# A change to a kernel

A Trainium2 kernel in Tile. Each change is traced through the code before it is run; then its result is given, and at the end why.

## The inputs

From the reference program:

~~~python
D_MODEL = 1024
BATCH = 1
SEQ = 2048
DEPTH = 1
GRID_W = 64
HEAD_DIM = 64
ATTN_WIDTH = D_MODEL // 2
N_HEADS = ATTN_WIDTH // HEAD_DIM
N_KV_HEADS = max(1, N_HEADS // 4)
KV_WIDTH = N_KV_HEADS * HEAD_DIM
CONV_CH = D_MODEL - ATTN_WIDTH
CONV_GROUPS = 8
CONV_GROUP_DIM = CONV_CH // CONV_GROUPS
MIX_WIDTH = ATTN_WIDTH + CONV_CH
IN_COLS = ATTN_WIDTH + 2 * KV_WIDTH + 2 * CONV_CH
CONV_WIDTH = 31
FFN_CONV_WIDTH = 3
D_FF = (11 * D_MODEL // 4 + 127) // 128 * 128
ROPE_THETA = 10000.0
ROPE_FREQS = HEAD_DIM // 4
Q_BLOCK = 128
EPS = 1e-6
ALPHA = (2.0 * DEPTH) ** 0.25
BETA = (8.0 * DEPTH) ** -0.25
kernel_name = "hybrid_attn_conformer_convffn_deepnorm_adaln"
_first_inputs = setup_inputs
_narrow_inputs = setup_inputs
~~~

The reference program's inputs, by name, type and shape:

~~~text
x: float32 [1, 2048, 1024]
c: float32 [1, 1024]
w_ada: float32 [1, 1024, 6144]
b_ada: float32 [1, 6144]
w_in: float32 [1, 1024, 1792]
q_norm_g: float32 [1, 64]
k_norm_g: float32 [1, 64]
conv_dw_w: float32 [1, 31, 512]
conv_dw_b: float32 [1, 512]
conv_ln_g: float32 [1, 512]
conv_ln_b: float32 [1, 512]
w_conv_pw2: float32 [1, 512, 512]
attn_out_g: float32 [1, 8, 64]
conv_out_g: float32 [1, 8, 64]
w_o: float32 [1, 1024, 1024]
ln1_g: float32 [1, 1024]
ln1_b: float32 [1, 1024]
w_up: float32 [1, 1024, 5632]
ffn_dw_w: float32 [1, 3, 5632]
ffn_dw_b: float32 [1, 5632]
w_down: float32 [1, 2816, 1024]
ln2_g: float32 [1, 1024]
ln2_b: float32 [1, 1024]
~~~

## The kernel

This version passes the check below. Parts that the changes do not touch are left out, as marked.

~~~python
from contextlib import ExitStack
import numpy as np
import concourse.bass as bass
import concourse.tile as tile
from concourse import mybir
from concourse._compat import with_exitstack
from concourse.masks import make_identity
F32 = mybir.dt.float32
F32R = mybir.dt.float32r
AF = mybir.ActivationFunctionType
ALU = mybir.AluOpType
AX = mybir.AxisListType.X
PSUM = bass.MemoryType.PSUM
DRAM = bass.MemoryType.DRAM
P = 128
D = 1024
S = 2048
NT = 16
KD = D // P
NH = 8
HD = 64
DFF = 2816
NJ = DFF // P
CW = 31
EPS = 1e-6
ALPHA = 2.0 ** 0.25
@with_exitstack
def layer_kernel(ctx, tc, x, cT, w_ada, b_ada, w_in, qg2, kg2, rope, conv_t, cmask, mmask,
                 conv_b, conv_ln_g, conv_ln_b, w_pw2, attn_g, conv_g, w_o, ln1, w_up,
                 dw_w, dw_b, w_down, ln2, out, upto=99, dbg=None):
    nc = tc.nc
    V, A, G, T, SY = nc.vector, nc.scalar, nc.gpsimd, nc.tensor, nc.sync
    dbg = dbg or {}
    x_v = x.rearrange("(h b r s) d -> h r s b d", h=2, b=64, r=8)
    out_v = out.rearrange("(h b r s) d -> h r s b d", h=2, b=64, r=8)
    def pool(es, name, side="left", space=None):
        kw = dict(space=space) if space is not None else dict(side=side)
        return es.enter_context(tc.tile_pool(name=name, bufs=1, reuse_waits="tile", **kw))
    const = pool(ctx, "const")
    dram = ctx.enter_context(tc.tile_pool(name="dram", bufs=1, space=DRAM))
    q_d = dram.tile([NT, P, 512], F32, name="q_d")
    h_d = dram.tile([NT, P, 512], F32, name="h_d")
    mix_d = dram.tile([KD, P, S], F32, name="mix_d")
    mod_d = dram.tile([4, D], F32, name="mod_d")
    x1_d = dram.tile([NT, P, D], F32, name="x1_d")
    u_d = dram.tile([2, 2, 2, P, 4, 512], F32, name="u_d")
    t_d = dram.tile([2, 4, P, 4, 512], F32, name="t_d")
    g_d = dram.tile([NJ, P, S], F32, name="g_d")
    ident = const.tile([P, P], F32, name="ident")
    make_identity(nc, ident)
    ones = const.tile([P, P], F32, name="ones")
    V.memset(ones, 1.0)
    blk = const.tile([P, 2], F32, name="blk")
# ... lines 54 to 56 left out
    mhalf = const.tile([P, 32], F32, name="mhalf")
    V.memset(mhalf, -0.5)
    agc = const.tile([P, 4], F32, name="agc")
    cgc = const.tile([P, 4], F32, name="cgc")
    clg = const.tile([P, 4], F32, name="clg")
    clb = const.tile([P, 4], F32, name="clb")
    gf = const.tile([P, 2 * NJ], F32, name="gf")
    psx = ExitStack()
    psp = pool(psx, "psp", space=PSUM)
    def bank():
        return psp.tile([P, 512], F32, name="b", bufs=8)
    def load_rows(t, s):
        for i in range(2):
            SY.dma_start(t[i * 64:(i + 1) * 64], x_v[s // 8, s % 8, i])
    def rstd_of(pl, var, n, tag):
        t = pl.tile([P, n], F32, name=tag + "_e", bufs=3)
        V.tensor_scalar(t, var, EPS, None, op0=ALU.add)
        r = pl.tile([P, n], F32, name=tag + "_r", bufs=3)
        G.tensor_tensor(r, t, mhalf[:, 0:n], op=ALU.pow)
        return r
    def ln_stats(pl, src, tag):
        n = src.shape[-1] // 512
        st = pl.tile([P, n, 6], F32, name=tag + "_st", bufs=3)
        for i in range(n):
            V.bn_stats(st[:, i, :], src[:, i * 512:(i + 1) * 512])
        mv = pl.tile([P, 2], F32, name=tag + "_mv", bufs=3)
        V.bn_aggr(mv, st)
        return mv[:, 0:1], rstd_of(pl, mv[:, 1:2], 1, tag)
    def affine(dst, src, mu, r, g, b):
        V.scalar_tensor_tensor(dst, src, mu, g, op0=ALU.subtract, op1=ALU.mult)
        V.scalar_tensor_tensor(dst, dst, r, b, op0=ALU.mult, op1=ALU.add)
    def affine3(pl, dst, src, mu, r, g, b, tag):
        nm = pl.tile([P, 1], F32, name=tag + "_n", bufs=3)
        G.tensor_scalar(nm, mu, r, -1.0, op0=ALU.mult, op1=ALU.mult)
        A.activation(dst, src, AF.Identity, scale=r, bias=nm)
        G.tensor_tensor(dst, dst, g, op=ALU.mult)
        V.tensor_tensor(dst, dst, b, op=ALU.add)
    def mm3(ps, wh, wl, mh, ml, first, last):
        T.matmul(ps, lhsT=wh, rhs=mh, start=first, stop=False)
        T.matmul(ps, lhsT=wh, rhs=ml, start=False, stop=False)
        T.matmul(ps, lhsT=wl, rhs=mh, start=False, stop=last)
    def split(hi, lo, src, eh=None, el=None):
        if eh is None:
            A.activation(hi, src, AF.Copy)
        else:
            eh.tensor_scalar(hi, src, 1.0, 0.0, op0=ALU.mult, op1=ALU.add)
        (el or V).tensor_tensor(lo, src, hi.bitcast(F32), op=ALU.subtract)
    def transpose4(src, w=P):
        ps = bank()
        for i in range(4):
            T.transpose(ps[:, i * P:(i + 1) * P], src(i), ident)
        return ps
    kv = ExitStack()
    kvp = pool(kv, "kvp")
    K1 = kvp.tile([P, 2, S], F32R, name="K1")
    vt = kvp.tile([P, NT, P], F32, name="vt")
    units = [(p, c) for c in range(4) for p in range(4)]
    prep0 = []
    mmk = kvp.tile([P, 2, 4], F32, name="mmk")
    SY.dma_start(mmk[64:72], mmask)
    def drain(gen, n=None):
        while n is None or n > 0:
            if next(gen, "end") == "end":
                return
            n = None if n is None else n - 1
    def unit_prep(pl, p, c, res):
        g = p // 2
        mm = pl.tile([P, 8, 4], F32, name="mm", bufs=2)
        mz = pl.tile([P, 72], F32, name="mz", bufs=2)
        V.memset(mz, 0.0)
        qd = []
        for h in range(2):
            t = pl.tile([P, 4, 2, 64], F32, name="qd", bufs=3)
# ... lines 130 to 134 left out
        for h in range(2):
            ps = transpose4(lambda i: qd[h][:, i].rearrange("p a d -> p (a d)"))
            q1 = pl.tile([P, 512], F32R, name="q1%d" % h, bufs=2)
            q2 = pl.tile([P, 512], F32R, name="q2%d" % h, bufs=2)
# ... lines 139 to 161 left out
    with ExitStack() as ph:
# ... lines 163 to 168 left out
        chunks = {"kv": (512, 256), "q": (0, 512), "g": (1280, 512), "a": (768, 512)}
        def alloc_w(pl, *names):
            for n in names:
                wih[n] = pl.tile([P, KD, chunks[n][1]], F32R, name="wh_" + n)
                wil[n] = pl.tile([P, KD, chunks[n][1]], F32R, name="wl_" + n)
        alloc_w(wi, "kv", "q")
        alloc_w(wi2, "g", "a")
        qgt = wks.tile([P, 2, 64], F32, name="qgt")
        kgt = wks.tile([P, 2, 64], F32, name="kgt")
        cs = wks.tile([P, KD], F32, name="cs")
        row_h = wks.tile([P, D], F32, name="row_h")
        row_s = wks.tile([P, D], F32, name="row_s")
        ste = ExitStack()
        st = pool(ste, "st")
        def t4k(shape=(P, D), stage=False):
            if stage:
                return st.tile(list(shape), F32, name="stage", bufs=10)
            return wks.tile(list(shape), F32, name="x", bufs=3)
        c_sb = wks.tile([P, KD], F32, name="c_sb")
        SY.dma_start(c_sb, cT)
        A.activation(cs, c_sb, AF.Silu)
        def load_x(s):
            xt = t4k()
            load_rows(xt, s)
            return xt
        def load_w(n, stage=False):
            c0, w = chunks[n]
            kk = D // w
            for k in range(0, KD, kk):
                raw = t4k((P, kk, w), stage)
                SY.dma_start(raw, w_in[k * P:(k + kk) * P, c0:c0 + w].rearrange("(k p) c -> p k c", p=P))
                split(wih[n][:, k:k + kk, :], wil[n][:, k:k + kk, :], raw)
        def ada_row(v):
            r = t4k(stage=True)
            SY.dma_start(r[0:1, :], b_ada[0:1, v * D:(v + 1) * D])
            return r
        csb = st.tile([P, KD, P], F32, name="csb")
# ... lines 206 to 208 left out
        acc = row_s
# ... lines 210 to 222 left out
        b1 = ada_row(1)
# ... lines 224 to 234 left out
        def ada_later():
            for i, v in enumerate((2, 3, 4, 5)):
                for h in range(2):
                    c0 = v * D + h * 512
                    acc = wk.tile([P, 512], F32, name="acc", bufs=1)
                    for k in range(KD):
                        raw = wk.tile([P, 512], F32, name="ar", bufs=3)
# ... lines 242 to 247 left out
                    br = wk.tile([P, 512], F32, name="ar", bufs=3)
# ... lines 249 to 261 left out
        def prep(s, xt=None):
            xt = xt if xt is not None else load_x(s)
            mu, r = ln_stats(wk, xt, "ln0")
            affine(xt, xt, mu, r, row_s, row_h)
            uh = wk.tile([P, KD, P], F32R, name="uh", bufs=3)
            ul = wk.tile([P, KD, P], F32R, name="ul", bufs=3)
            for hf in range(2):
                ps = transpose4(lambda i: xt[:, (hf * 4 + i) * P:(hf * 4 + i + 1) * P])
                pv = ps.rearrange("p (k t) -> p k t", t=P)
                split(uh[:, hf * 4:(hf + 1) * 4, :], ul[:, hf * 4:(hf + 1) * 4, :], pv)
            return uh, ul
        def proj(u, n):
            w = chunks[n][1]
            ps = bank()
            for k in range(KD):
                mm3(ps[:, 0:w], u[0][:, k, :], u[1][:, k, :], wih[n][:, k, :], wil[n][:, k, :],
                    k == 0, k == KD - 1)
            return ps
        def rms_rope(ps, n, gt, dst, tag):
            pv = ps.rearrange("p (h d) -> p h d", d=64)
            sq = wk.tile([P, n, 64], F32, name=tag + "a", tag="qa", bufs=1)
            A.activation(sq, pv, AF.Square)
            ss = wk.tile([P, n], F32, name=tag + "ss", bufs=2)
            V.tensor_reduce(ss, sq, axis=AX, op=ALU.add)
            V.tensor_scalar(ss, ss, 1.0 / 64, EPS, op0=ALU.mult, op1=ALU.add)
            r = wk.tile([P, n], F32, name=tag + "rst", bufs=2)
            G.tensor_tensor(r, ss, mhalf[:, 0:n], op=ALU.pow)
            qn = wk.tile([P, n, 64], F32, name=tag + "n", tag="qn", bufs=1)
            V.tensor_tensor(qn, pv, r.unsqueeze(2).broadcast_to([P, n, 64]), op=ALU.mult)
            t1 = wk.tile([P, n, 64], F32, name=tag + "b", tag="qa", bufs=1)
# ... lines 292 to 299 left out
        def keys(s, u):
            rt = wk.tile([P, 2, 64], F32, name="rt", bufs=2)
            SY.dma_start(rt, rope[:, s, :, :])
            gq = wk.tile([P, 2, 64], F32, name="gq", bufs=4)
            gk = wk.tile([P, 2, 64], F32, name="gk", bufs=2)
            G.tensor_tensor(gq, rt, qgt, op=ALU.mult)
            G.tensor_tensor(gk, rt, kgt, op=ALU.mult)
            ps = proj(u, "kv")
            A.activation(vt[:, s, :], ps[:, 128:256], AF.Copy)
            kr = wk.tile([P, 2, 64], F32, name="kr", bufs=2)
            rms_rope(ps[:, 0:128], 2, gk, kr, "k")
            return gq, kr
        def keys_end(s, kr):
            kp = bank()[:, 0:2 * P].rearrange("p (g t) -> p g t", g=2)
            for g in range(2):
                kd = wk.tile([P, 2, 64], F32, name="kd", bufs=2)
                G.tensor_scalar(kd, kr[:, g:g + 1, :].broadcast_to([P, 2, 64]), 1.0, 0.0,
                                op0=ALU.mult, op1=ALU.add)
                T.transpose(kp[:, g, :], kd.rearrange("p a d -> p (a d)"), ident)
            dst = K1[:, :, s * P:(s + 1) * P]
            A.activation(dst, kp, AF.Copy)
            V.tensor_tensor(dst[64:128], kp[64:128], dst[64:128].bitcast(F32), op=ALU.subtract)
        def queries(s, u, gq):
            ps = proj(u, "q")
            qr = wk.tile([P, 8, 64], F32, name="qr", tag="qr", bufs=3)
            rms_rope(ps, 8, gq, qr, "q")
            SY.dma_start(q_d[s], qr.rearrange("p h d -> p (h d)"))
        def glu(s, u):
            pg = proj(u, "g")
            yield
            sg = wk.tile([P, 512], F32, name="sg", tag="qr", bufs=3)
            A.activation(sg, pg, AF.Sigmoid)
            pa = proj(u, "a")
            V.tensor_tensor(sg, pa, sg, op=ALU.mult)
            SY.dma_start(h_d[s], sg)
            yield
# ... lines 336 to 338 left out
        wk = pool(ph, "wkA")
# ... lines 340 to 344 left out
        bg = ada_later()
# ... lines 346 to 389 left out
    ph = ExitStack()
    at = pool(ph, "at")
    wk = pool(ph, "wkB")
    K2 = at.tile([P, 2, S], F32R, name="K2")
# ... lines 394 to 397 left out
    def rescale(pl, o, gain, r):
        rb = pl.tile([P, 4, 2, 64], F32, name="rb", bufs=1)
        A.activation(rb, r.rearrange("p (i h) -> p i h", h=2).unsqueeze(3).broadcast_to([P, 4, 2, 64]), AF.Copy)
        ps = transpose4(lambda i: rb[:, i].rearrange("p h d -> p (h d)"))
        V.scalar_tensor_tensor(o, o, gain, ps, op0=ALU.mult, op1=ALU.mult)
    def unit_end(p, c, po, lp, ld):
        o = wk.tile([P, 512], F32, name="o", bufs=2)
        A.activation(o, po, AF.Copy)
        V.tensor_tensor(lp, lp, ld, op=ALU.add)
        osq = wk.tile([P, 512], F32, name="osq", bufs=1)
        A.activation(osq, o, AF.Square)
        ls = wk.tile([P, 8], F32, name="ls", bufs=2)
        yield
        yield
        pl = bank()
        for i in range(2):
            T.matmul(pl[i * 64:(i + 1) * 64, :], lhsT=ones[:, 0:64], rhs=lp[:, i, :], start=True, stop=True)
        l2 = wk.tile([P, 512], F32, name="l2", bufs=1)
        A.activation(l2, pl, AF.Square, scale=EPS ** 0.5)
        V.tensor_tensor(osq, osq, l2, op=ALU.add)
        yield
        yield
        st = bank()
# ... lines 421 to 424 left out
        for _ in range(5):
# ... lines 426 to 429 left out
    def unit_main(p, c, q, step, pvs):
# ... lines 431 to 433 left out
        lp = wk.tile([P, 2, 512], F32, name="lp", bufs=1)
        ld = wk.tile([P, 2, 512], F32, name="ld", bufs=1)
        first = {}
        for kt in range(NT):
            k1 = K1[:, g, kt * P:(kt + 1) * P]
            k2 = K2[0:72, g, kt * P:(kt + 1) * P]
            pr = wk.tile([P, 2, 512], F32, name="pr", bufs=5)
# ... lines 441 to 448 left out
            def pv(kt=kt, pr=pr):
                for i in range(2):
                    T.matmul(po[i * 64:(i + 1) * 64, :], lhsT=vt[:, kt, g * 64:(g + 1) * 64],
                             rhs=pr[:, i, :], start=kt == 0, stop=kt == NT - 1)
                if kt == NT - 1:
                    ends.append(unit_end(p, c, po, lp, ld))
# ... lines 455 to 466 left out
    rows = {}
    wrx = ExitStack()
    mixes = {}
    def load_wo():
        wr = pool(wrx, "wr", "right")
        wp = pool(wox, "wpC", "right")
        g1 = wp.tile([P, D], F32, name="row_g1")
        SY.dma_start(g1, mod_d[0:1].broadcast_to([P, D]))
        for k in range(KD):
            raw = wp.tile([P, D], F32, name="rw", bufs=1)
            SY.dma_start(raw, w_o[k * P:(k + 1) * P, :])
            woh.append(wp.tile([P, D], F32R, name="woh%d" % k))
            wol.append(wp.tile([P, D], F32R, name="wol%d" % k))
# ... lines 480 to 485 left out
        def load_mix(t):
            raw = wp.tile([P, KD, P], F32, name="mr", bufs=1)
            SY.dma_start(raw, mix_d[:, :, t * P:(t + 1) * P].rearrange("k p t -> p k t"))
            mh = wp.tile([P, KD, P], F32R, name="mh", bufs=2)
            ml = wp.tile([P, KD, P], F32R, name="ml", bufs=2)
            split(mh, ml, raw, None, G)
            mixes[t] = mh, ml
        mixes["load"] = load_mix
        mixes["raw"] = [wr.tile([P, KD, P], F32, name="wr%d" % i) for i in range(2)]
# ... lines 495 to 497 left out
    def conv_work():
        ce = ExitStack()
        cv = pool(ce, "cv", "right")
        cm = cv.tile([P, 8], F32, name="cm")
        SY.dma_start(cm, cmask)
        cb = cv.tile([P, 512], F32, name="cb")
        SY.dma_start(cb, conv_b.broadcast_to([P, 512]))
        hc = cv.tile([P, NT, 512], F32, name="hc")
# ... lines 506 to 511 left out
        def front(g4):
            ct = c1.tile([P, 4, 48], F32, name="ct", bufs=2)
            SY.dma_start(ct, conv_t[:, g4 * 4:(g4 + 1) * 4, :])
            hT = c1.tile([P, 4, 130], F32, name="hT", bufs=2)
            G.memset(hT[:, :, 0:1], 0.0)
            G.memset(hT[:, :, 129:130], 0.0)
            hg = c1.tile([P, 4, NT, 8], F32, name="hg", bufs=2)
            A.activation(hg.rearrange("p g s c -> p s g c"),
                         hc[:, :, g4 * 32:(g4 + 1) * 32].rearrange("p s (g c) -> p s g c", c=8), AF.Copy)
            tz = c1.tile([P, 4, 48, 8], F32, name="tz", bufs=2)
# ... lines 522 to 524 left out
            return hT, hg, tz
        def mid(hT, hg, tz):
            pq = transpose4(lambda i: hg[:, i].rearrange("p s c -> p (s c)"))
            A.activation(hT[:, :, 1:129], pq.rearrange("p (g b) -> p g b", g=4), AF.Copy)
# ... lines 529 to 555 left out
        pwh = c2.tile([P, 4, 512], F32R, name="pwh")
        pwl = c2.tile([P, 4, 512], F32R, name="pwl")
        for k in range(4):
            raw = c2.tile([P, 512], F32, name="raw", bufs=1)
# ... lines 560 to 562 left out
        for c in range(4):
            yh = c2.tile([P, 4, 512], F32R, name="yh", bufs=1)
            yl = c2.tile([P, 4, 512], F32R, name="yl", bufs=1)
            y = c2.tile([P, 4, 512], F32, name="y", bufs=1)
# ... lines 567 to 575 left out
            for k in range(4):
                th = c2.tile([P, 512], F32, name="th", bufs=2)
# ... lines 578 to 582 left out
            ot = c2.tile([P, 4, 512], F32, name="ot", bufs=1)
            rs = c2.tile([P, 4, 8], F32, name="rs", bufs=1)
            for m in range(4):
# ... lines 586 to 592 left out
                osq = c2.tile([P, 512], F32, name="cq", bufs=1)
# ... lines 594 to 620 left out
    def start_prep(i):
        if i < len(units):
            res = []
            gen = unit_prep(wk, *units[i], res)
            next(gen)
            preps.append((gen, res))
# ... lines 627 to 629 left out
    pvs = []
    def step():
        for e in list(ends):
            if next(e, "end") == "end":
                ends.remove(e)
        if preps:
            drain(preps[0][0], 2 if state["n"] % 3 == 0 else 1)
        if state["unit"] > 0:
            drain(conv, 1)
        state["n"] += 1
# ... lines 640 to 650 left out
    def out_mm(t):
        res = []
        mh, ml = mixes.pop(t)
        for n in range(2):
            sl = slice(n * 512, (n + 1) * 512)
            ps = bank()
            for k in range(KD):
                mm3(ps, mh[:, k, :], ml[:, k, :], woh[k][:, sl], wol[k][:, sl], k == 0, k == KD - 1)
                for e in list(ends):
                    next(e, None)
            res.append(ps)
        return res
    pend = [out_mm(0), out_mm(1)]
    for e in ends:
        drain(e)
    ph.close()
    kv.close()
    if upto < 2:
        SY.dma_start(dbg["mix_d"], mix_d)
        wox.close()
        wrx.close()
        psx.close()
        return
    b1x = ExitStack()
    b2x = ExitStack()
    b1 = pool(b1x, "b1")
    md = b1.tile([P, 2, KD], F32, name="md")
    dww = b1.tile([P, 3, 2 * NJ], F32, name="dww")
    dwb = b1.tile([P, 2 * NJ], F32, name="dwb")
    hs0 = b1.tile([P, 2 * NJ], F32, name="hs0")
    hs1 = b1.tile([P, 2 * NJ], F32, name="hs1")
    ys = b1.tile([P, 2 * NJ], F32, name="ys")
    ops = {}
    opools = {}
    def refill(i, h, pl, eng=None):
        bp, n = (b1, 6) if i < 3 else (opools["b2"], 8)
        o3 = [bp.tile([P, 3, 512], F32R, name="o3", bufs=n) for _ in range(2)]
        o1 = [bp.tile([P, 512], F32R, name="o1", bufs=n) for _ in range(2)]
        ops[i] = [[o3[x][:, k] for k in range(3)] + [o1[x]] for x in range(2)]
        src = (u_d[h, 0, 0], t_d[h, 1], u_d[h, 1, 0], t_d[h, 2], t_d[h, 0], t_d[h, 3], u_d[h, 1, 1])[i]
        hi, lo = ops[i]
        for k in range(4):
            st = pl.tile([P, 512], F32, name="stg", bufs=2)
            SY.dma_start(st, src[:, k])
            split(hi[k], lo[k], st, None, G if k == 3 else V)
            yield
    def combine(h, pl, n):
        for k in range(4):
            b = {}
            for i in (0, 1):
                for j in (0, 1):
                    b[i, j] = pl.tile([P, 512], F32, name="cb", bufs=n)
                    SY.dma_start(b[i, j], u_d[h, i, j, :, k])
            yield
            for i, x, y in ((0, (0, 0), (0, 1)), (2, (0, 1), (1, 1)), (1, (1, 1), (0, 0)), (3, (1, 0), (1, 1))):
                if i == 0 or i == 2:
                    G.tensor_tensor(b[x], b[y], b[x], op=ALU.subtract)
                else:
                    G.tensor_tensor(b[x], b[x], b[y], op=ALU.subtract)
                SY.dma_start(t_d[h, i, :, k], b[x])
                yield
    def load_up(n):
        j = n % NJ
        for i, t in enumerate(mixes["raw"]):
            c0 = (1 - i) * DFF + j * P
            SY.dma_start(t, w_up[:, c0:c0 + P].rearrange("(k p) c -> p k c", p=P))
    cx = ExitStack()
    wk = pool(cx, "wkC")
    cs2 = ExitStack()
    lg = wk.tile([P, D], F32, name="lg")
    lb = wk.tile([P, D], F32, name="lb")
    SY.dma_start(lg, ln1[0:1].broadcast_to([P, D]))
    SY.dma_start(lb, ln1[1:2].broadcast_to([P, D]))
    for i, v in enumerate((1, 2)):
        SY.dma_start(md[:, i], mod_d[v].rearrange("(k p) -> p k", p=P))
    SY.dma_start(dww, dw_w)
    SY.dma_start(dwb, dw_b)
    def load_xt(t):
        xt = wk.tile([P, D], F32, name="xt", bufs=3)
        load_rows(xt, t)
        return xt
    def norm1(t, pss, xt):
        z = wk.tile([P, D], F32, name="z", bufs=2)
        for n in range(2):
            sl = slice(n * 512, (n + 1) * 512)
            V.scalar_tensor_tensor(z[:, sl], xt[:, sl], ALPHA, pss[n], op0=ALU.mult, op1=ALU.add)
        mu, r = ln_stats(wk, z, "l1")
        affine3(wk, z, z, mu, r, lg, lb, "l1")
        SY.dma_start(x1_d[t], z)
        mu, r = ln_stats(wk, z, "l2")
        nm = wk.tile([P, 1], F32, name="l2_n", bufs=3)
        G.tensor_scalar(nm, mu, r, -1.0, op0=ALU.mult, op1=ALU.mult)
        A.activation(xt, z, AF.Identity, scale=r, bias=nm)
    def second_in(t, xt):
        h, r = divmod(t, 8)
        ut = wk.tile([P, KD, P], F32, name="ut", bufs=1)
        for hf in range(2):
            ps = transpose4(lambda i: xt[:, (hf * 4 + i) * P:(hf * 4 + i + 1) * P])
            for i in range(4):
                k = hf * 4 + i
                A.activation(ut[:, k], ps[:, i * P:(i + 1) * P], AF.Identity, scale=md[:, 1, k:k + 1],
                             bias=md[:, 0, k:k + 1])
            c0 = r % 4 * P
            SY.dma_start(u_d[h, hf, r // 4, :, :, c0:c0 + P], ut[:, hf * 4:hf * 4 + 4])
    stg = pool(cs2, "stgC")
    def ahead():
        load_up(0)
        yield from combine(0, stg, 4)
        for i in range(3):
            yield from refill(i, 0, stg)
    bg = ahead()
    xs = {t: load_xt(t) for t in range(3)}
    for t in range(NT):
        if t >= 2:
            pss = out_mm(t)
        else:
            pss = pend[t]
        if t + 2 < NT:
            mixes["load"](t + 2)
        norm1(t, pss, xs[t])
        if t >= 10:
            drain(bg, 6)
        if t >= 2:
            second_in(t - 2, xs.pop(t - 2))
            if t + 1 < NT:
                xs[t + 1] = load_xt(t + 1)
    drain(bg)
    cs2.close()
    wox.close()
    opools["b2"] = pool(b2x, "b2", "right")
    if upto < 3:
        second_in(NT - 2, xs[NT - 2])
        second_in(NT - 1, xs[NT - 1])
        SY.dma_start(dbg["x1_d"], x1_d)
        SY.dma_start(dbg["u_d"], u_d)
        for e in (b2x, wrx, cx, b1x, psx):
            e.close()
        return
    dx = ExitStack()
    ws = pool(dx, "wsD", "right")
    dl = ExitStack()
    NB = 960
    wops = {}
    def wtiles(n, i):
        wops[n, i] = [ws.tile([P, 4, P], F32R, name="w" + x, bufs=7) for x in "hl"]
        return wops[n, i]
    def wprep(n):
        rg, rv = mixes["raw"]
        s = [ws.tile([P, 4, P], F32, name="s%d" % i, bufs=1) for i in range(4)]
        G.tensor_tensor(s[0], rv[:, 0:4], rv[:, 4:8], op=ALU.add)
        split(*wtiles(n, 0), rg[:, 0:4])
        yield
        G.tensor_tensor(s[1], s[0], rg[:, 0:4], op=ALU.subtract)
        split(*wtiles(n, 1), s[1])
        yield
        G.tensor_tensor(s[2], rg[:, 0:4], rv[:, 0:4], op=ALU.subtract)
        split(*wtiles(n, 2), rg[:, 4:8])
        yield
        G.tensor_tensor(s[3], rg[:, 4:8], s[1], op=ALU.subtract)
        split(*wtiles(n, 3), s[2])
        yield
        split(*wtiles(n, 4), s[0])
        yield
        split(*wtiles(n, 5), rv[:, 4:8])
        if n + 1 < 2 * NJ:
            load_up(n + 1)
        yield
        split(*wtiles(n, 6), s[3])
        yield
    def product(ps, a, b, nk, first):
        for k in range(nk):
            for x, y in ((0, 0), (0, 1), (1, 0)):
                T.matmul(ps, lhsT=a[x][:, k, :], rhs=b[y][k], start=first and k == 0 and (x, y) == (0, 0),
                         stop=k == nk - 1 and x == 1, skip_group_check=True)
    def evac(q, z, hg, hv):
        X, Y, Z = z["b"]
        if q == 0:
            z["p1"] = ws.tile([P, 512], F32, name="p1", bufs=1)
            A.activation(z["p1"], X, AF.Copy)
        elif q == 1:
            z["u2"] = ws.tile([P, 512], F32, name="u2", bufs=1)
            V.tensor_tensor(z["u2"], Y, z["p1"], op=ALU.add)
        elif q == 2:
            A.activation(hg[:, 0:512], X, AF.Copy)
        elif q == 3:
            z["u3"] = ws.tile([P, 512], F32, name="u3", bufs=1)
            V.tensor_tensor(z["u3"], Y, z["p1"], op=ALU.add)
        elif q == 4:
            V.tensor_tensor(hv[:, 512:], Z, z["u3"], op=ALU.add)
        elif q == 5:
            V.tensor_tensor(hv[:, 0:512], Y, z["p1"], op=ALU.add)
        else:
            V.tensor_tensor(hg[:, 512:], Z, z["u2"], op=ALU.add)
    def taps(y, hh, h, ch):
        w0, w1, w2 = (dww[:, i, ch:ch + 1] for i in range(3))
        def add(dst, src, w):
            V.scalar_tensor_tensor(y[:, dst], hh[:, src], w, y[:, dst], op0=ALU.mult, op1=ALU.add)
        A.activation(y, hh, AF.Identity, bias=dwb[:, ch:ch + 1], scale=w1)
        add(slice(64, 1024), slice(0, 960), w0)
        yield
        add(slice(0, 960), slice(64, 1024), w2)
        yield
        add(slice(1, 64), slice(960, 1023), w0)
        add(slice(960, 1023), slice(1, 64), w2)
        if h == 0:
            V.tensor_copy(hs0[:, ch:ch + 1], hh[:, 1023:1024])
            V.tensor_copy(ys[:, ch:ch + 1], y[:, 1023:1024])
        else:
            V.scalar_tensor_tensor(y[:, 0:1], hs0[:, ch:ch + 1], w0, y[:, 0:1], op0=ALU.mult, op1=ALU.add)
            V.tensor_copy(hs1[:, ch:ch + 1], hh[:, 0:1])
    def post(n, hg, hv):
        h, j = divmod(n, NJ)
        yg = opools["wkD"].tile([P, 1024], F32, name="y", bufs=3)
        yield from taps(yg, hg, h, NJ + j)
        A.activation(yg, yg, AF.Gelu)
        yv = opools["wkD"].tile([P, 1024], F32, name="y", bufs=3)
        yield from taps(yv, hv, h, j)
        yield
        V.tensor_tensor(yv, yv, yg, op=ALU.mult)
        SY.dma_start(g_d[j, :, h * 1024:(h + 1) * 1024], yv)
    bnk = "XYXYZYZ"
    drain(wprep(0))
    prev = None
    comb = None
    for n in range(2 * NJ):
        h, j = divmod(n, NJ)
        z = {}
        hg = ws.tile([P, 1024], F32, name="hg", bufs=1)
        banks = {}
        z["b"] = [None] * 3
        wp = wprep(n + 1) if n + 1 < 2 * NJ else iter(())
        for q in range(7):
            x = bnk[q]
            if n == 0 and q < 4:
                drain(refill(3 + q, 0, ws))
            first = x not in banks
            if first:
                banks[x] = z["b"]["XYZ".index(x)] = bank()
            product(banks[x], wops.pop((n, q)), ops[q], 4, first)
            if q == 4:
                if n == 0:
                    second_in(NT - 1, xs[NT - 1])
                    cx.close()
                    opools["wkD"] = pool(dl, "wkD")
                hv = opools["wkD"].tile([P, 1024], F32, name="hv", bufs=1)
            evac(q, z, hg, hv if q in (4, 5) else None)
            next(wp, None)
            if prev is not None:
                next(prev, None)
            if n == NJ - 1:
                drain(refill(q, 1, ws))
            if comb is not None:
                next(comb, None)
            if n == 0 and q == 1:
                second_in(NT - 2, xs[NT - 2])
        if n == 0:
            comb = combine(1, opools["wkD"], 4)
        if prev is not None:
            drain(prev)
        prev = post(n, hg, hv)
    drain(prev)
    V.tensor_tensor(gf, hs1, dww[:, 2, :], op=ALU.mult)
    V.tensor_tensor(ys, ys, gf, op=ALU.add)
    A.activation(gf[:, NJ:], ys[:, NJ:], AF.Gelu)
    V.tensor_tensor(gf[:, 0:NJ], ys[:, 0:NJ], gf[:, NJ:], op=ALU.mult)
    dl.close()
    dx.close()
    b2x.close()
    wrx.close()
    b1x.close()
    psx.close()
    if upto < 4:
        SY.dma_start(dbg["g_d"], g_d)
        SY.dma_start(dbg["gf"], gf)
        return
    with ExitStack() as ph:
        wp = pool(ph, "wpE", "right")
        wk = pool(ph, "wkE")
        pp = pool(ph, "ppE", space=PSUM)
        HJ = NJ // 2
        acc = [wk.tile([P, D], F32, name="acc", bufs=NT) for _ in range(NT)]
        rows = {}
        for n, src in (("g2", mod_d[3:4]), ("lg", ln2[0:1]), ("lb", ln2[1:2])):
            rows[n] = wk.tile([P, D], F32, name="r2_" + n)
        for hf in range(2):
            wd = []
            for j in range(HJ):
                raw = wp.tile([P, D], F32, name="r4", bufs=2)
                SY.dma_start(raw, w_down[(hf * HJ + j) * P:(hf * HJ + j + 1) * P, :])
                wh = wp.tile([P, D], F32R, name="wdh", bufs=HJ)
                wl = wp.tile([P, D], F32R, name="wdl", bufs=HJ)
                split(wh, wl, raw)
                wd.append((wh, wl))
            if hf == 0:
                for n, src in (("g2", mod_d[3:4]), ("lg", ln2[0:1]), ("lb", ln2[1:2])):
                    SY.dma_start(rows[n], src.broadcast_to([P, D]))
            for s in range(NT):
                gr = wk.tile([P, HJ, P], F32, name="gr", bufs=2)
                SY.dma_start(gr, g_d[hf * HJ:(hf + 1) * HJ, :, s * P:(s + 1) * P].rearrange("j p t -> p j t"))
                if s == 7:
                    V.tensor_copy(gr[:, :, 127], gf[:, hf * HJ:(hf + 1) * HJ])
                gh = wk.tile([P, HJ, P], F32R, name="gh", bufs=2)
                gl = wk.tile([P, HJ, P], F32R, name="gl", bufs=2)
                split(gh, gl, gr)
                pss = [pp.tile([P, 512], F32, name="pd", bufs=8) for _ in range(2)]
                for j in range(HJ):
                    for n in range(2):
                        sl = slice(n * 512, (n + 1) * 512)
                        mm3(pss[n], gh[:, j, :], gl[:, j, :], wd[j][0][:, sl], wd[j][1][:, sl],
                            j == 0, j == HJ - 1)
                for n in range(2):
                    sl = slice(n * 512, (n + 1) * 512)
                    if hf == 0:
                        A.activation(acc[s][:, sl], pss[n], AF.Copy)
                    else:
                        V.tensor_tensor(acc[s][:, sl], pss[n], acc[s][:, sl], op=ALU.add)
                if hf == 0:
                    continue
                z = acc[s]
                x1 = wp.tile([P, D], F32, name="r4", bufs=2)
                SY.dma_start(x1, x1_d[s])
                V.tensor_tensor(z, z, rows["g2"], op=ALU.mult)
                V.scalar_tensor_tensor(z, x1, ALPHA, z, op0=ALU.mult, op1=ALU.add)
                mu, r = ln_stats(wk, z, "l3")
                affine(z, z, mu, r, rows["lg"], rows["lb"])
                for i in range(2):
                    SY.dma_start(out_v[s // 8, s % 8, i], z[i * 64:(i + 1) * 64])
def _tables():
    row = np.repeat(np.arange(S // 64, dtype=np.float32), 64)
    col = np.tile(np.arange(64, dtype=np.float32), S // 64)
    inv = np.float32(10000.0) ** (-np.arange(16, dtype=np.float32) / np.float32(16))
    ar, ac = row[:, None] * inv, col[:, None] * inv
    cos = np.concatenate([np.cos(ar), np.cos(ar), np.cos(ac), np.cos(ac)], 1)
    sin = np.concatenate([-np.sin(ar), np.sin(ar), -np.sin(ac), np.sin(ac)], 1)
    rope = np.stack([cos, sin], 1).astype(np.float32).reshape(2, 64, 8, 2, 2, 64)
    rope = rope.transpose(3, 1, 0, 2, 4, 5).reshape(P, NT, 2, 64)
    cmask = (np.arange(P)[:, None] % 8 == np.arange(8)).astype(np.float32)
    mmask = np.zeros((8, 2, 4), np.float32)
    for h in range(2):
        for i in range(4):
            mmask[h * 4 + i, h, i] = 1
    return rope, cmask, mmask
def _layout(i):
    f = {n: np.asarray(a) for n, a in i.items()}
    rope, cmask, mmask = _tables()
    sw = np.arange(64).reshape(2, 2, 16)[:, ::-1].reshape(64)
    def cols(a):
        return a.reshape(-1, P).T
    qg, kg = f["q_norm_g"][0], f["k_norm_g"][0]
    ww = np.pad(f["conv_dw_w"][0], ((16, 17), (0, 0)))
# ... lines 1001 to 1003 left out
    a = dict(
# ... lines 1005 to 1009 left out
        attn_g=cols(f["attn_out_g"][0].reshape(-1)), conv_g=cols(f["conv_out_g"][0].reshape(-1)),
        w_o=f["w_o"][0], ln1=np.concatenate([f["ln1_g"], f["ln1_b"]]), w_up=f["w_up"][0],
        dw_w=f["ffn_dw_w"][0].reshape(3, 2 * NJ, P).transpose(2, 0, 1), dw_b=cols(f["ffn_dw_b"][0]),
        w_down=f["w_down"][0], ln2=np.concatenate([f["ln2_g"], f["ln2_b"]]))
    return {n: np.ascontiguousarray(v) for n, v in a.items()}
def kernel(**inputs):
    import concourse.bacc as _bacc
    from concourse.bass_utils import run_bass_kernel_spmd as _run
    nc = _bacc.Bacc("TRN2", target_bir_lowering=False, num_devices=1)
    arrays, args = {}, {}
    for name, a in _layout(inputs).items():
        arrays[f"in_{name}_dram"] = a
        args[name] = nc.dram_tensor(f"in_{name}_dram", a.shape, mybir.dt.from_np(a.dtype), kind="ExternalInput").ap()
    out = nc.dram_tensor("out_0_dram", (S, D), F32, kind="ExternalOutput").ap()
    with tile.TileContext(nc, schedule_with_timeline_sim=True) as tc:
        layer_kernel(tc, out=out, **args)
    r = _run(nc, [arrays], core_ids=[0])
    return r.results[0]["out_0_dram"].reshape(1, S, D)
~~~

## The check

Each version is built for the chip and then run in the instruction-level simulator with its race detector on. The run must end, and the outputs must be finite and agree with the reference within bounds. A version can fail by a data race, a semaphore race, a deadlock, NaN or inf, wrong values, a read of memory that it has not written, or a refusal by the build. The simulator fills memory that was never written with NaN and refuses most reads of bytes that still belong to an earlier tile. Tile gives a tile its slot at its first write; tiles of one tag take their slots in the order in which the code first writes them, while other ready work may be reordered; a deadlock over slots is found when the kernel is built.

## Change 1, to the kernel above

~~~diff
--- before.py
+++ after.py
@@ -46,6 +46,7 @@
     u_d = dram.tile([2, 2, 2, P, 4, 512], F32, name="u_d")
     t_d = dram.tile([2, 4, P, 4, 512], F32, name="t_d")
     g_d = dram.tile([NJ, P, S], F32, name="g_d")
+    w_d = dram.tile([7, P, NJ // 2, 512], F32, name="w_d")
     ident = const.tile([P, P], F32, name="ident")
     make_identity(nc, ident)
     ones = const.tile([P, P], F32, name="ones")
@@ -709,11 +710,32 @@
                     G.tensor_tensor(b[x], b[x], b[y], op=ALU.subtract)
                 SY.dma_start(t_d[h, i, :, k], b[x])
                 yield
-    def load_up(n):
-        j = n % NJ
-        for i, t in enumerate(mixes["raw"]):
-            c0 = (1 - i) * DFF + j * P
-            SY.dma_start(t, w_up[:, c0:c0 + P].rearrange("(k p) c -> p k c", p=P))
+    NU = 2 * NJ
+    HJ = NJ // 2
+    chunks = [(0, 3), (3, 6), (6, 9), (9, 11)]
+    phases = [(0, 3), (0, 0), (0, 1), (0, 2), (1, 2), (1, 3), (1, 0), (1, 1)]
+    sets = [(ph, e) for ph in range(8) for e in range(4)]
+    def chunk_of(n):
+        ph, e = sets[n - NU]
+        p, c = phases[ph]
+        return p * 4 + e, chunks[c]
+    def load_left(n):
+        rg, rv = mixes["raw"]
+        if n < NU:
+            j = n % NJ
+            for i, t in enumerate((rg, rv)):
+                c0 = (1 - i) * DFF + j * P
+                SY.dma_start(t, w_up[:, c0:c0 + P].rearrange("(k p) c -> p k c", p=P))
+            return
+        t, (j0, j1) = chunk_of(n)
+        m = j1 - j0
+        for i, r in enumerate((rg, rv)):
+            c0 = (t + 8 * i) * P
+            for x in range(2):
+                SY.dma_start(r[:, x * m:(x + 1) * m],
+                             g_d[x * HJ + j0:x * HJ + j1, :, c0:c0 + P].rearrange("j p t -> p j t"))
+                if t == 7 and i == 0:
+                    V.tensor_copy(r[:, x * m:(x + 1) * m, P - 1], gf[:, x * HJ + j0:x * HJ + j1])
     cx = ExitStack()
     wk = pool(cx, "wkC")
     cs2 = ExitStack()
@@ -754,7 +776,7 @@
             SY.dma_start(u_d[h, hf, r // 4, :, :, c0:c0 + P], ut[:, hf * 4:hf * 4 + 4])
     stg = pool(cs2, "stgC")
     def ahead():
-        load_up(0)
+        load_left(0)
         yield from combine(0, stg, 4)
         for i in range(3):
             yield from refill(i, 0, stg)
@@ -791,56 +813,62 @@
     dl = ExitStack()
     NB = 960
     wops = {}
-    def wtiles(n, i):
-        wops[n, i] = [ws.tile([P, 4, P], F32R, name="w" + x, bufs=7) for x in "hl"]
-        return wops[n, i]
     def wprep(n):
         rg, rv = mixes["raw"]
-        s = [ws.tile([P, 4, P], F32, name="s%d" % i, bufs=1) for i in range(4)]
-        G.tensor_tensor(s[0], rv[:, 0:4], rv[:, 4:8], op=ALU.add)
-        split(*wtiles(n, 0), rg[:, 0:4])
-        yield
-        G.tensor_tensor(s[1], s[0], rg[:, 0:4], op=ALU.subtract)
-        split(*wtiles(n, 1), s[1])
-        yield
-        G.tensor_tensor(s[2], rg[:, 0:4], rv[:, 0:4], op=ALU.subtract)
-        split(*wtiles(n, 2), rg[:, 4:8])
-        yield
-        G.tensor_tensor(s[3], rg[:, 4:8], s[1], op=ALU.subtract)
-        split(*wtiles(n, 3), s[2])
-        yield
-        split(*wtiles(n, 4), s[0])
-        yield
-        split(*wtiles(n, 5), rv[:, 4:8])
-        if n + 1 < 2 * NJ:
-            load_up(n + 1)
-        yield
-        split(*wtiles(n, 6), s[3])
+        m = 4 if n < NU else chunk_of(n)[1][1] - chunk_of(n)[1][0]
+        s = [ws.tile([P, 4, P], F32, name="s%d" % i, bufs=1)[:, 0:m] for i in range(2)]
+        a11, a12, a21, a22 = rg[:, 0:m], rg[:, m:2 * m], rv[:, 0:m], rv[:, m:2 * m]
+        def put(i, src):
+            w = [ws.tile([P, 4, P], F32R, name="w" + x, bufs=7)[:, 0:m] for x in "hl"]
+            wops[n, i] = w
+            split(*w, src)
+        G.tensor_tensor(s[0], a21, a22, op=ALU.add)
+        put(0, a11)
+        yield
+        G.tensor_tensor(s[1], s[0], a11, op=ALU.subtract)
+        put(1, s[1])
+        yield
+        G.tensor_tensor(a21, a11, a21, op=ALU.subtract)
+        put(2, a12)
+        yield
+        G.tensor_tensor(a12, a12, s[1], op=ALU.subtract)
+        put(3, a21)
+        yield
+        put(4, s[0])
+        yield
+        put(5, a22)
+        yield
+        put(6, a12)
+        if n + 1 < NU + 32:
+            load_left(n + 1)
         yield
     def product(ps, a, b, nk, first):
         for k in range(nk):
             for x, y in ((0, 0), (0, 1), (1, 0)):
                 T.matmul(ps, lhsT=a[x][:, k, :], rhs=b[y][k], start=first and k == 0 and (x, y) == (0, 0),
                          stop=k == nk - 1 and x == 1, skip_group_check=True)
-    def evac(q, z, hg, hv):
+    def evac(q, z, c):
         X, Y, Z = z["b"]
-        if q == 0:
-            z["p1"] = ws.tile([P, 512], F32, name="p1", bufs=1)
-            A.activation(z["p1"], X, AF.Copy)
-        elif q == 1:
-            z["u2"] = ws.tile([P, 512], F32, name="u2", bufs=1)
-            V.tensor_tensor(z["u2"], Y, z["p1"], op=ALU.add)
-        elif q == 2:
-            A.activation(hg[:, 0:512], X, AF.Copy)
-        elif q == 3:
-            z["u3"] = ws.tile([P, 512], F32, name="u3", bufs=1)
-            V.tensor_tensor(z["u3"], Y, z["p1"], op=ALU.add)
-        elif q == 4:
-            V.tensor_tensor(hv[:, 512:], Z, z["u3"], op=ALU.add)
-        elif q == 5:
-            V.tensor_tensor(hv[:, 0:512], Y, z["p1"], op=ALU.add)
+        if q in (0, 1, 3):
+            t = ws.tile([P, 512], F32, name=("p1", "u2", "", "u3")[q], bufs=1)
+            if q == 0:
+                z["p1"] = t
+                A.activation(t, X, AF.Copy)
+            else:
+                V.tensor_tensor(t, Y, z["p1"], op=ALU.add)
+                z["u2" if q == 1 else "u3"] = t
+            if z["add"]:
+                x = c[((1, 0), (0, 1), None, (1, 1))[q]]
+                G.tensor_tensor(x, x, t, op=ALU.add)
+            return
+        at, ps, u = {2: ((0, 0), X, None), 4: ((1, 1), Z, "u3"), 5: ((1, 0), Y, "p1"), 6: ((0, 1), Z, "u2")}[q]
+        x = c[at]
+        if z["add"]:
+            V.tensor_tensor(x, ps, x, op=ALU.add)
+        elif u is None:
+            A.activation(x, ps, AF.Copy)
         else:
-            V.tensor_tensor(hg[:, 512:], Z, z["u2"], op=ALU.add)
+            V.tensor_tensor(x, ps, z[u], op=ALU.add)
     def taps(y, hh, h, ch):
         w0, w1, w2 = (dww[:, i, ch:ch + 1] for i in range(3))
         def add(dst, src, w):
@@ -868,113 +896,144 @@
         yield
         V.tensor_tensor(yv, yv, yg, op=ALU.mult)
         SY.dma_start(g_d[j, :, h * 1024:(h + 1) * 1024], yv)
+    def down_ops():
+        wkD = opools["wkD"]
+        g2 = wkD.tile([P, D], F32, name="g2")
+        SY.dma_start(g2, mod_d[3:4].broadcast_to([P, D]))
+        yield
+        for j in range(HJ):
+            b = {}
+            for i in (0, 1):
+                for k in (0, 1):
+                    b[i, k] = wkD.tile([P, 512], F32, name="cb", bufs=4)
+                    SY.dma_start(b[i, k], w_down[(i * HJ + j) * P:(i * HJ + j + 1) * P, k * 512:(k + 1) * 512])
+            yield
+            for i, k in ((0, 0), (0, 1), (1, 1), (1, 0)):
+                G.tensor_tensor(b[i, k], b[i, k], g2[:, k * 512:(k + 1) * 512], op=ALU.mult)
+                if (i, k) != (0, 1):
+                    SY.dma_start(w_d[{(0, 0): 0, (1, 1): 6, (1, 0): 2}[i, k], :, j], b[i, k])
+                yield
+            for i, x, y, f in ((4, (0, 0), (0, 1), 1), (3, (0, 1), (1, 1), 1), (1, (1, 1), (0, 0), 0),
+                               (5, (1, 0), (1, 1), 0)):
+                u, v = (b[y], b[x]) if f else (b[x], b[y])
+                G.tensor_tensor(b[x], u, v, op=ALU.subtract)
+                SY.dma_start(w_d[i, :, j], b[x])
+                yield
+    def refill_down(i, c):
+        j0, j1 = chunks[c]
+        bp, n = (b1, 6) if i < 3 else (opools["b2"], 8)
+        o3 = [bp.tile([P, 3, 512], F32R, name="o3", bufs=n) for _ in range(2)]
+        ops[i] = [[o3[x][:, k] for k in range(j1 - j0)] for x in range(2)]
+        for k in range(j1 - j0):
+            st = ws.tile([P, 512], F32, name="stg", bufs=2)
+            SY.dma_start(st, w_d[i, :, j0 + k])
+            split(ops[i][0][k], ops[i][1][k], st)
     bnk = "XYXYZYZ"
+    ND = NU + 32
+    bg = {}
+    def run_set(n, m, z, blocks, step):
+        wp = wprep(n + 1) if n + 1 < ND else iter(())
+        z["b"] = [None] * 3
+        for q in range(7):
+            x = "XYZ".index(bnk[q])
+            first = z["b"][x] is None
+            if first:
+                z["b"][x] = bank()
+            product(z["b"][x], wops.pop((n, q)), ops[q], m, first)
+            evac(q, z, blocks(q))
+            next(wp, None)
+            step(q)
     drain(wprep(0))
-    prev = None
-    comb = None
-    for n in range(2 * NJ):
+    prev = iter(())
+    for n in range(NU):
         h, j = divmod(n, NJ)
-        z = {}
-        hg = ws.tile([P, 1024], F32, name="hg", bufs=1)
-        banks = {}
-        z["b"] = [None] * 3
-        wp = wprep(n + 1) if n + 1 < 2 * NJ else iter(())
-        for q in range(7):
-            x = bnk[q]
-            if n == 0 and q < 4:
-                drain(refill(3 + q, 0, ws))
-            first = x not in banks
-            if first:
-                banks[x] = z["b"]["XYZ".index(x)] = bank()
-            product(banks[x], wops.pop((n, q)), ops[q], 4, first)
+        hh = {"g": ws.tile([P, 1024], F32, name="hg", bufs=1)}
+        if n == 0:
+            drain(refill(3, 0, ws))
+        def blocks(q):
             if q == 4:
                 if n == 0:
                     second_in(NT - 1, xs[NT - 1])
                     cx.close()
                     opools["wkD"] = pool(dl, "wkD")
-                hv = opools["wkD"].tile([P, 1024], F32, name="hv", bufs=1)
-            evac(q, z, hg, hv if q in (4, 5) else None)
-            next(wp, None)
-            if prev is not None:
-                next(prev, None)
+                hh["v"] = opools["wkD"].tile([P, 1024], F32, name="hv", bufs=1)
+            return {(i, k): hh[x][:, k * 512:(k + 1) * 512] for i, x in enumerate("gv") if x in hh for k in (0, 1)}
+        def step(q):
+            next(prev, None)
             if n == NJ - 1:
                 drain(refill(q, 1, ws))
-            if comb is not None:
-                next(comb, None)
+            if n == NU - 1:
+                refill_down(q, phases[0][1])
+            if n == 0 and q < 3:
+                drain(refill(4 + q, 0, ws))
+            if "c" in bg:
+                next(bg["c"], None)
             if n == 0 and q == 1:
                 second_in(NT - 2, xs[NT - 2])
+        run_set(n, 4, {"add": False}, blocks, step)
         if n == 0:
-            comb = combine(1, opools["wkD"], 4)
-        if prev is not None:
-            drain(prev)
-        prev = post(n, hg, hv)
+            bg["c"] = combine(1, opools["wkD"], 4)
+        if n == NJ:
+            bg["c"] = down_ops()
+        drain(prev)
+        prev = post(n, hh["g"], hh["v"])
     drain(prev)
+    drain(bg["c"])
     V.tensor_tensor(gf, hs1, dww[:, 2, :], op=ALU.mult)
     V.tensor_tensor(ys, ys, gf, op=ALU.add)
     A.activation(gf[:, NJ:], ys[:, NJ:], AF.Gelu)
     V.tensor_tensor(gf[:, 0:NJ], ys[:, 0:NJ], gf[:, NJ:], op=ALU.mult)
     dl.close()
-    dx.close()
-    b2x.close()
-    wrx.close()
-    b1x.close()
-    psx.close()
-    if upto < 4:
-        SY.dma_start(dbg["g_d"], g_d)
-        SY.dma_start(dbg["gf"], gf)
-        return
-    with ExitStack() as ph:
-        wp = pool(ph, "wpE", "right")
-        wk = pool(ph, "wkE")
-        pp = pool(ph, "ppE", space=PSUM)
-        HJ = NJ // 2
-        acc = [wk.tile([P, D], F32, name="acc", bufs=NT) for _ in range(NT)]
-        rows = {}
-        for n, src in (("g2", mod_d[3:4]), ("lg", ln2[0:1]), ("lb", ln2[1:2])):
-            rows[n] = wk.tile([P, D], F32, name="r2_" + n)
-        for hf in range(2):
-            wd = []
-            for j in range(HJ):
-                raw = wp.tile([P, D], F32, name="r4", bufs=2)
-                SY.dma_start(raw, w_down[(hf * HJ + j) * P:(hf * HJ + j + 1) * P, :])
-                wh = wp.tile([P, D], F32R, name="wdh", bufs=HJ)
-                wl = wp.tile([P, D], F32R, name="wdl", bufs=HJ)
-                split(wh, wl, raw)
-                wd.append((wh, wl))
-            if hf == 0:
-                for n, src in (("g2", mod_d[3:4]), ("lg", ln2[0:1]), ("lb", ln2[1:2])):
-                    SY.dma_start(rows[n], src.broadcast_to([P, D]))
-            for s in range(NT):
-                gr = wk.tile([P, HJ, P], F32, name="gr", bufs=2)
-                SY.dma_start(gr, g_d[hf * HJ:(hf + 1) * HJ, :, s * P:(s + 1) * P].rearrange("j p t -> p j t"))
-                if s == 7:
-                    V.tensor_copy(gr[:, :, 127], gf[:, hf * HJ:(hf + 1) * HJ])
-                gh = wk.tile([P, HJ, P], F32R, name="gh", bufs=2)
-                gl = wk.tile([P, HJ, P], F32R, name="gl", bufs=2)
-                split(gh, gl, gr)
-                pss = [pp.tile([P, 512], F32, name="pd", bufs=8) for _ in range(2)]
-                for j in range(HJ):
-                    for n in range(2):
-                        sl = slice(n * 512, (n + 1) * 512)
-                        mm3(pss[n], gh[:, j, :], gl[:, j, :], wd[j][0][:, sl], wd[j][1][:, sl],
-                            j == 0, j == HJ - 1)
-                for n in range(2):
-                    sl = slice(n * 512, (n + 1) * 512)
-                    if hf == 0:
-                        A.activation(acc[s][:, sl], pss[n], AF.Copy)
-                    else:
-                        V.tensor_tensor(acc[s][:, sl], pss[n], acc[s][:, sl], op=ALU.add)
-                if hf == 0:
-                    continue
-                z = acc[s]
-                x1 = wp.tile([P, D], F32, name="r4", bufs=2)
-                SY.dma_start(x1, x1_d[s])
-                V.tensor_tensor(z, z, rows["g2"], op=ALU.mult)
-                V.scalar_tensor_tensor(z, x1, ALPHA, z, op0=ALU.mult, op1=ALU.add)
-                mu, r = ln_stats(wk, z, "l3")
-                affine(z, z, mu, r, rows["lg"], rows["lb"])
-                for i in range(2):
-                    SY.dma_start(out_v[s // 8, s % 8, i], z[i * 64:(i + 1) * 64])
+    wk = pool(dl, "wkE")
+    lg = wk.tile([P, D], F32, name="lg")
+    lb = wk.tile([P, D], F32, name="lb")
+    SY.dma_start(lg, ln2[0:1].broadcast_to([P, D]))
+    SY.dma_start(lb, ln2[1:2].broadcast_to([P, D]))
+    acc = {}
+    nacc = [0]
+    def load_acc(t):
+        for x in range(2):
+            for k in range(2):
+                i = nacc[0] % 16
+                nacc[0] += 1
+                pl, name, bufs = (b1, "o1", 6) if i < 6 else (opools["b2"], "o1", 8) if i < 14 else (wk, "o1", 2)
+                a = pl.tile([P, 512], F32, name="ac", tag=name, bufs=bufs)
+                SY.dma_start(a, x1_d[t + 8 * x, :, k * 512:(k + 1) * 512])
+                A.activation(a, a, AF.Copy, scale=ALPHA)
+                acc[t, x, k] = a
+    def finish(t, x, fast):
+        a = [acc.pop((t, x, k)) for k in range(2)]
+        st = wk.tile([P, 2, 6], F32, name="l3_st", bufs=3)
+        for k in range(2):
+            V.bn_stats(st[:, k, :], a[k])
+        mv = wk.tile([P, 2], F32, name="l3_mv", bufs=3)
+        V.bn_aggr(mv, st)
+        mu, r = mv[:, 0:1], rstd_of(wk, mv[:, 1:2], 1, "l3")
+        for k in range(2):
+            sl = slice(k * 512, (k + 1) * 512)
+            if fast:
+                affine(a[k], a[k], mu, r, lg[:, sl], lb[:, sl])
+            else:
+                affine3(wk, a[k], a[k], mu, r, lg[:, sl], lb[:, sl], "l3")
+            for i in range(2):
+                SY.dma_start(out_v[x, t, i, :, sl], a[k][i * 64:(i + 1) * 64])
+    load_acc(0)
+    for n in range(NU, ND):
+        ph, e = sets[n - NU]
+        t, (j0, j1) = chunk_of(n)
+        if ph % 4 == 0 and e < 3:
+            load_acc(t + 1)
+        def step(q):
+            if e == 3 and ph < 7 and phases[ph + 1][1] != phases[ph][1]:
+                refill_down(q, phases[ph + 1][1])
+            if ph % 4 == 3 and q >= 5:
+                finish(t, 6 - q, n == ND - 1)
+        run_set(n, j1 - j0, {"add": True}, lambda q: {(x, k): acc[t, x, k] for x in range(2) for k in range(2)
+                                                      if (t, x, k) in acc}, step)
+        if ph == 3 and e == 3:
+            load_acc(4)
+    for e in (dl, dx, b2x, wrx, b1x, psx):
+        e.close()
 def _tables():
     row = np.repeat(np.arange(S // 64, dtype=np.float32), 64)
     col = np.tile(np.arange(64, dtype=np.float32), S // 64)
~~~

### Trace

1. The hunks, in order.
- `w_d`: a new DRAM tile, 7 × 128 × 11 × 512.
- `load_up` becomes `load_left`. For n ≥ NU it fills `mixes["raw"]` from `g_d`, with a patch from `gf`. `chunks`, `phases` and `sets` set the order.
- `ahead` calls `load_left(0)`.
- `wprep`: two `s` tiles instead of four, with S3 and S4 written in place in `rv` and `rg`. The load of n+1 moves after `put(6, a12)`. `evac` takes a block dictionary and an `add` flag.
- `down_ops`: scales w_down by g2 and writes `w_d`, with tag `cb` of `wkD` and a new `g2` tile. `refill_down`: tags `o3` and `stg`.
- `run_set` and the up loop are restructured, and the `refill` calls of n = 0 move.
- The final phase is replaced: accumulators on tag `o1` in `b1`, `b2` and `wkE`, then `load_acc`, `finish`, and a loop over n = 44..75.

2. Constants: NJ = 2816/128 = 22, NU = 44, HJ = 11, ND = 76. `sets` has 8 × 4 = 32 entries. The chunks 3+3+3+2 = 11 cover each half of K. Every pair (p, c) with p in 0..1 and c in 0..3 occurs once in `phases`, so the sum over K is complete whatever its order.

3. Does the in-place `wprep` keep its values? S1 = a21+a22 is taken first. S2 = S1−a11. Then a21 becomes a11−a21 and is put as operand 3. `put(2, a12)` comes before `G.tensor_tensor(a12, a12, s[1], ...)`, and operand 6 takes the new a12. Operand 5 is a22, untouched. The old list was a11, S2, a12, S3, S1, a22, S4, and the new one is the same. The next load is traced after the last read of the raw tiles, so Tile gives it the write-after-read waits. This closes.

4. Do the w tiles have slots? `product` pops (n,q) before `next(wp)` makes (n+1,q), so the eighth tile of a tag follows the last read of the first, with bufs=7. For n = 0, `refill(3)` runs before the set and refills 4, 5, 6 after q = 0, 1, 2. Product 4 at q = 4 then finds its operands. This closes.

5. `evac`: with `add` false, (0,0) = X, (1,1) = Z+u3, (1,0) = Y+p1 and (0,1) = Z+u2, which are the old hg and hv halves. With `add` true, p1 goes to (1,0), u2 to (0,1), u3 to (1,1), and the PSUM value is added later. That gives the same four sums. The VectorE ops have one PSUM input, and the GpSimd adds use only SBUF, as the Trainium skill's PSUM page requires. This closes.

6. Is `w_d` right and ready? The differences are index 4 = b01−b00, index 3 = b11−b01, index 1 = b11−(b01−b00), index 5 = b10−index 1. They match `combine` and the source order in `refill`. Raw 0, 6 and 2 are stored before their tiles are overwritten. `down_ops` starts after n = 22 and has 1 + 11 × 9 = 100 yields. The steps of n = 23..43 give 147 nexts, so it has ended before `refill_down` at n = 43. `combine(1)` needs about 20 nexts after n = 0 and is over before it is replaced. This closes.

7. Space in the up phase: `s` drops from four tiles of 4 × 128 × 4 = 2048 bytes to two, −4096 bytes in `ws`. `g2` adds 1024 × 4 = 4096 bytes in `wkD`. The net is zero while both are live. `wkE` holds lg and lb (8192), two `o1` (4096) and small tiles, less than `wkD`'s hv, y and cb.

8. Who writes `g_d` before `load_left` reads it? Each `run_set(n)` uses `wprep(n + 1)`, whose seventh next runs `load_left(n + 2)`.
- Run of n = 0: `load_left(2)`, still w_up.
- Middle run, n = 20: `load_left(22)`, j = 0, w_up.
- Run of n = 42: `wprep(43)` ends with `if n + 1 < NU + 32: load_left(n + 1)`, that is `load_left(44)`.

For n = 44, `sets[0]` = (0, 0) and `phases[0]` = (0, 3), so t = 0 and the chunk is (9, 11), m = 2. The reads are `g_d[x * HJ + j0:x * HJ + j1, :, c0:c0 + P]`. With x = 0 they take rows 9..10, with x = 1 rows 20..21. With i = 0 the columns are 0..127, with i = 1 c0 = 8 × 128 = 1024, columns 1024..1151.

9. When are rows 20 and 21, columns 1024..2047, written? The only writer is `SY.dma_start(g_d[j, :, h * 1024:(h + 1) * 1024], yv)` in `post(n)`. Row 20 with h = 1 is n = 42, and row 21 with h = 1 is n = 43. `prev = post(n, hh["g"], hh["v"])` is created only after `run_set(42)` has returned. Its body runs during `run_set(43)`, and that of 43 runs in the `drain(prev)` after the loop. Both writes are therefore traced after the read from step 8.

10. Could Tile still place the write first? Dependencies follow trace order, so this pair is a write after a read, and the write waits for the read. The two post(42)/post(43) writes cannot come earlier. It is thus not an unordered pair, so not a race. The bytes read, `g_d[20:22, :, 1024:1152]`, have no earlier writer: `g_d` is its own DRAM tile, and h = 0 posts touch only columns 0..1023.

11. The next load: `run_set(43)` ends with `load_left(45)`, t = 1, again rows 20..21 and columns 1152..1279. `post(42)` has five yields and its write is traced by the sixth next, before this load, so row 20 is there. Row 21 is still unwritten. `load_left(46)` onward comes after the drain and is sound.

12. The `gf` patch: t = 7 first occurs at phase 4, e = 3, after `gf` is computed. Accumulators: 16 tiles for t = 0..3 fill the 6+8+2 `o1` slots, and `load_acc(4)` follows the eighth `finish`. `finish` of x = 1 at q = 5 comes after (1,0) and (1,1) are complete, and x = 0 at q = 6 after (0,1). These close.

13. Weighing: the one fault is the first down phase taking chunk 3, whose rows 20 and 21 for the second token half are not yet produced when they are prefetched two sets ahead. It is certain on every schedule, and no space or operand fault was found before it. The DMA into `rv[:, 2:4]` takes never-written DRAM bytes, which the simulator holds as NaN. S1 and product 5 would carry them on, but the read comes first. The expected failure is a read of unwritten memory, with NaN as its possible face.

Verdict before the run: it reads memory that it has not written, or goes out of bounds (chance of passing: 3 in 100).

### Result

The version produced NaN or inf.

~~~text
NonfiniteError: g_d_67 has 32768 nan elements, 100%
~~~

## Trying a fix

Steps 8 and 9 found it: 32768 = 2 × 128 × 128 is `g_d[20:22, :, 1024:1152]`, wholly unwritten, hence 100%. Step 11's load shares the fault. The first phase must take rows finished long before; reordering `phases` supplies that and keeps the prefetch.

~~~diff
--- before.py
+++ after.py
@@ -714,5 +714,5 @@
     HJ = NJ // 2
     chunks = [(0, 3), (3, 6), (6, 9), (9, 11)]
-    phases = [(0, 3), (0, 0), (0, 1), (0, 2), (1, 2), (1, 3), (1, 0), (1, 1)]
+    phases = [(0, 0), (0, 3), (0, 1), (0, 2), (1, 2), (1, 3), (1, 0), (1, 1)]
     sets = [(ph, e) for ph in range(8) for e in range(4)]
     def chunk_of(n):
~~~

`load_left(44)` and `load_left(45)` now read rows 0..2 and 11..13, whose last second-half write is `post(35)`. Chunk 3 first loads as n = 48 during run 46, after the drain. Every pair still occurs once, and the first refill's `w_d` rows 0..2 are ready. Three tiles fit the raw, w and `o3` widths without more space. The main risk is a fault in the down phase that the early stop hid. Chance of passing: 86 in 100.

The patched version passed the check.

The run confirms that the new order cures the fault and that nothing hidden behind it fails the check; the patched version was not run on a chip. No dependency is added by hand, and the prefetch and all eight (half, chunk) pairs stay. The sentence of the try that the first phase "must take rows finished long before" is stricter than the rule: only `load_left(44)` and `load_left(45)` are traced before the final `drain(prev)` has ended, and they need only that the stores of the bytes they read are traced earlier. Only the two-tile chunk's place at the head is given up. The changes of chunk that call `refill_down` inside the down phase remain six. The pass tests the change's other hunks together, not singly.

## Why change 1 failed

The deciding rule is that Tile takes its dependencies in trace order, so a read must be traced after the write whose data it needs. A read traced first is ordered before that write, and it gets whatever the DRAM held. The old kernel read `g_d` only after the final `drain(prev)`.

A chip would be harmed too (not run): the order puts old DRAM contents into the product, with wrong sums and no error.

The trace in hindsight. Steps 8 and 9 decided it, and step 10 rightly made this an ordered read of unwritten bytes and not a race. The recount agrees elsewhere: 100 yields against 147 nexts in step 6, and five yields in `post` in step 11. The cause was found, but the end of step 13 named the wrong form of failure: it and the verdict expected the read of unwritten memory to be reported first, with NaN only as a possible face. The result was NaN, found on `g_d` itself. The patched version keeps the in-place `wprep`, the `w_d` order and the accumulator slots, so its pass bears out the outcome of steps 3 to 7 and 12 in the simulator.

To carry over. When a prefetch made for one loop is extended across the boundary into the next phase, compute which set issues the first loads and whether the delayed stores of the bytes that they read have been traced before them. Stores of other bytes may come later, as those of `post(42)` and `post(43)` still come after `load_left(44)` in the patched version.
